# A change to a kernel

A Trainium2 kernel in raw Bass. Each change is traced through the code before it is run; then its result is given, and at the end why.

## The inputs

From the reference program:

~~~python
D_MODEL = 1024
BATCH = 1
SEQ = 256
DEPTH = 2
GRID_W = 64
CTX_LEN = 256
HEAD_DIM = 64
A_Q_HEADS = 8
A_KV_HEADS = 2
B_HEADS = 4
B_KEY_DIM = 128
B_VAL_DIM = 128
HGRN_CHUNK = 32
C_HEADS = 16
NA_ROWS = 8
NA_COLS = 16
D_FF = 2816
CONV_W = 3
ROPE_THETA = 10000.0
Q_BLOCK = 128
EPS = 1e-6
ATTN_SCALE = HEAD_DIM ** -0.5
HGRN_SCALE = B_KEY_DIM ** -0.5
N_EVEN = (DEPTH + 1) // 2
N_ODD = DEPTH // 2
A_Q_W = A_Q_HEADS * HEAD_DIM
A_KV_W = A_KV_HEADS * HEAD_DIM
B_K_W = B_HEADS * B_KEY_DIM
B_V_W = B_HEADS * B_VAL_DIM
EVEN_IN_W = A_Q_W + 2 * A_KV_W + 3 * B_K_W + 2 * B_V_W
EVEN_SPLITS = (A_Q_W, A_Q_W + A_KV_W, A_Q_W + 2 * A_KV_W, A_Q_W + 2 * A_KV_W + B_K_W,
               A_Q_W + 2 * A_KV_W + 2 * B_K_W, A_Q_W + 2 * A_KV_W + 3 * B_K_W,
               A_Q_W + 2 * A_KV_W + 3 * B_K_W + B_V_W)
EVEN_OUT_W = A_Q_W + B_V_W
C_W = C_HEADS * HEAD_DIM
CHUNK = 64
N_BRANCH = 3
POOL_GROUPS = 4
POOL_GW = 128
POOL_W = POOL_GROUPS * POOL_GW
ML_HEADS = 4
ML_DH = 128
def setup_inputs(seed=0):
    out = dict(first_inputs(seed))
    for name, value in second_inputs(seed + 1).items():
        if name != "x":
            out[name + "_2"] = value
    return out
def setup_inputs(seed=0):
    import zlib
    import numpy as np
    out = dict(_drawn_inputs(seed))
    spreads = {}
    factors = {'even_q_norm': 3.875,
     'even_k_norm': 3.469,
     'odd_rpb': 4.942,
     'ml_b_i_2': 64.0,
     'moe_b_router_2': 6.178,
     'ml_norm_g_2': 3.133}
    for name, (base, spread) in spreads.items():
        noise = np.random.default_rng([zlib.crc32(name.encode()), seed]).standard_normal(out[name].shape)
        drawn = base * np.exp(spread * noise) if base else spread * noise
        out[name] = __import__('jax').numpy.asarray(drawn.astype(out[name].dtype))
    for name, factor in factors.items():
        out[name] = (out[name] * factor).astype(out[name].dtype)
    return out
~~~

## The kernel

This version passes the check below. Parts that the changes do not touch are left out, as marked.

~~~python
import numpy as np
import concourse.bass as bass
from concourse import mybir
from contextlib import ExitStack
P = 128
D, T, TC = 1024, 256, 512
KT = D // P
DEPTH = 2
A_HEADS, A_KV, DH = 8, 2, 64
B_HEADS, DK = 4, 128
C_HEADS = 16
GRID_W, NA_ROWS, NA_COLS = 64, 8, 16
D_FF, FT = 2816, 2816 // P
POOL_WINDOWS = (2, 4, 8, 16)
ML_HEADS, FOX_HEADS = 4, 8
# ... lines 16 to 18 left out
NEG = -1e30
CAP = 96
# ... lines 21 to 23 left out
MOD_A = 8
# ... lines 25 to 33 left out
def columns(parts):
    at, out = 0, {}
    for name, width in parts:
        out[name] = at
        at += width
# ... lines 39 to 45 stand in the diff
                 + [(f"n{i}_{l}", KT) for l in range(DEPTH) for i in range(4)]
                 + [("q_norm", 1), ("k_norm", 1), ("out_norm", 1)]
# ... lines 48 to 54 left out
def build(nc, dram, out):
    f32, u8, u32 = mybir.dt.float32, mybir.dt.uint8, mybir.dt.uint32
    ALU, ACT, AX = mybir.AluOpType, mybir.ActivationFunctionType, mybir.AxisListType
# ... lines 58 to 60 left out
    for name, n, _ in STAGES:
# ... lines 62 to 66 left out
    with ctx:
# ... lines 68 to 70 left out
        def S(name):
            if name not in sems:
                sems[name] = ctx.enter_context(nc.semaphore(name))
            return sems[name]
        ring = sb("ring", [P, NSLOT, SLOT])
        X = sb("X", [P, KT, TC])
        H = sb("H", [P, KT, TC])
        Y = sb("Y", [P, KT, TC])
        MIX = sb("MIX", [P, KT, TC])
        PROJ = sb("PROJ", [P, 12288])
        VT = sb("VT", [P, 2560])
        SC = sb("SC", [P, 2048])
        PR = sb("PR", [P, 2, TC])
        PTB = sb("PTB", [P, 2, TC])
# ... lines 85 to 88 left out
        MOD = sb("MOD", [P, DEPTH, 48, 2])
        AB = sb("AB", [P, 4, KT, 2])
        fst = sb("fst", [P, FIRST["_end"]])
        cs = MIX[:, 6, 0:32 * KT].rearrange("p (k c) -> p k c", c=32)
        stat = sb("stat", [P, 16])
        DEC = sb("DEC", [P, 16])
        ST = sb("ST", [P, B_HEADS, P])
        rows = sb("rows", [16, 6, T])
        qw = sb("qw", [P, 1])
        acol = sb("acol", [P, 2, ML_HEADS])
# ... lines 99 to 104 left out
        B = [ctx.enter_context(nc.psum_tensor(f"bank{i}", [P, 512], f32)) for i in range(8)]
        def C(name, width):
            return cst[:, CONSTS[name]:CONSTS[name] + width]
        def W(name, width):
            return par[:, PARAMS[name]:PARAMS[name] + width]
        ident, mean_d, mean_dk, mean_dh = C("ident", P), C("mean_d", P), C("mean_dk", P), C("mean_dh", P)
        ones = C("ones", P)
        eps = C("eps", 1)
        nsel = C("nsel", 12)
# ... lines 114 to 117 left out
        lin_free = S("lin_free")
        class Chain:
            def __init__(self, eng, name):
                self.eng, self.sem, self.n, self.off = eng, S(name), 0, 0
            def __call__(self, ins):
                self.n += 1
                ins.then_inc(self.sem, 1)
# ... lines 125 to 131 left out
        for name, _, _ in STAGES:
            tile_base[name] = tb
# ... lines 134 to 140 stand in the diff
        Q1 = PROJ[:, 0:2048].rearrange("p (k t) -> p k t", t=T)
        V1 = PROJ[:, 6144:10240].rearrange("p (k n) -> p k n", n=D)
        AV = VT[:, 0:512].rearrange("p (k n) -> p k n", n=P)
        BI = VT[:, 512:2560].rearrange("p (k n) -> p k n", n=512)
        P2 = PROJ[:, 0:24 * T].rearrange("p (k t) -> p k t", t=T)
# ... lines 146 to 176 stand in the diff
        def mod_u(n):
# ... lines 178 to 187 stand in the diff
            return MIX[:, 4 + h, T:TC]
# ... lines 189 to 210 left out
        SELW = Y[:, 5, 0:2 * CAP].rearrange("p (j n) -> p j n", n=CAP)
        SELT = Y[0:CAP, 6, 0:T]
        MW = flat(Y[:, 0:3, :]).rearrange("p (h t) -> p h t", h=ML_HEADS)
        MP = flat(Y[:, 3:6, :]).rearrange("p (h t) -> p h t", h=ML_HEADS)
        MH = flat(Y[:, 6:8, :]).rearrange("p (h t) -> p h t", h=ML_HEADS)
# ... lines 216 to 264 left out
        def _(pe):
# ... lines 266 to 281 left out
            def mod_turn(n):
                pe.wait_ge(S("mod_row"), n + 1)
                for t in range(2):
                    mm = pe.matmul(B[5][:, 4 * n + 2 * t:4 * n + 2 * t + 2], MROW[:, n % 2, t * P:(t + 1) * P],
                                   fst[:, FIRST["sel"]:FIRST["sel"] + 2], start=True, stop=True)
                mm.then_inc(S("mod_t"), 1)
            def mod_step(n):
                mod_unit(n)
                if n > MOD_A:
                    mod_turn(n - 1)
# ... lines 292 to 338 left out
            def down(name, width, late):
                h = hid(width)
                with pe.Fori(0, 16 // NSLOT) as it:
                    for j in range(NSLOT // 2):
                        if j == 0:
                            pe.wait_ge(S(late[0]), late[1] - late[2] * (FT - FT // 2))
                        down_tile(base[name] + 2 * j, tile_base[name] + j, j % 2, h, width, FT // 2, it, late=late)
            def gate_tile(l, i):
                w = ring[:, slot_of(base[f"gates{l}"] + i // 2), :].rearrange("p (k n) -> p k n", n=2 * P)
                if i % 2 == 0:
# ... lines 349 to 409 stand in the diff
                    if i >= 2:
                        pe.wait_ge(S("gqa_rt"), i - 1)
                    pe.matmul(B[4 + 2 * (i % 2)][:, 0:TC], mean_dh, MIX[:, i, :], start=True, stop=True).then_inc(S("gqa_ms"), 1)
# ... lines 413 to 469 left out
            def pool(l):
                wg = W(f"w_grp{l}", 4 * P).rearrange("p (g n) -> p g n", n=P)
                pe.wait_ge(S("pool_d"), 4 * l + 4)
                for g in range(4):
                    mm = pe.matmul(B[4 + g // 2][:, (g % 2) * T:(g % 2 + 1) * T], wg[:, g, :], P2[:, g, :], start=True, stop=True)
# ... lines 475 to 499 stand in the diff
                    w = unit(u)[:, 0:12 * P].rearrange("p (b k n) -> p b k n", b=3, n=P)
                    for b, src in enumerate((mix_pool, mix_ml, mix_fox)):
# ... lines 502 to 608 left out
            u0, t0 = base["proj0"], tile_base["proj0"]
# ... lines 610 to 614 left out
                tm_unit(u0 + 11 + j, t0 + 22 + 4 * j, 4)
# ... lines 616 to 622 stand in the diff
            pe.wait_ge(S("hg_mix"), 4)
            wout("wout0", MIX, TC)
# ... lines 625 to 633 left out
            for j in range(4):
                fm_unit(u0 + 4 + j, t0 + 8 + 2 * j, H, TC)
            for j in range(4):
# ... lines 637 to 643 stand in the diff
            pairs("up1", T, ("norm6_out", 0, 1))
            down("down1", T, ("ffn_hid", 2 * FT + 2, 1))
            norm(7, T)
            for l in range(DEPTH):
                norm(8 + 2 * l, T)
                u0, t0 = base[f"tproj{l}"], tile_base[f"tproj{l}"]
# ... lines 650 to 662 stand in the diff
                branch(l)
                wout(f"twout{l}", H[:, :, T:TC], T, ("merged", 8 * l, 1))
# ... lines 665 to 673 left out
        def _(act):
# ... lines 675 to 701 left out
            def conv_ffn(l, width):
# ... lines 703 to 705 left out
                def pair(j, it):
                    act.wait_ge(unit_done, it * NSLOT + (u0 + j + 1))
                    act.wait_ge(S("ffn_hid"), it * NSLOT + (l * FT + j + 1))
                    for t in range(2):
                        col = lambda w: cw[:, bass.ds(it * (4 * NSLOT) + 4 * (t * FT + j) + w, 1)]
                        mm = act.activation(CONV[:, j % 2, t, 0:width], B[(t0 + 2 * j + t) % 4][:, 0:width], ACT.Identity,
                                            bias=col(3), scale=col(1))
# ... lines 713 to 722 left out
            def mod_row(n):
                act.wait_ge(unit_done, mod_u(n) + 1)
                if n >= 2:
                    act.wait_ge(S("mod_t"), n - 1)
                act.activation(MROW[:, n % 2, :], mod_bank(n), ACT.Copy).then_inc(S("mod_row"), 1)
            def gate_tile(l, g):
                if g % 2 == 0:
# ... lines 730 to 764 stand in the diff
                    act.activation(MIX[:, i, :], proj0(i), ACT.Square).then_inc(S("gqa_sq"), 1)
                if i >= 1:
# ... lines 767 to 769 left out
                    act.activation(GRT[(i - 1) % 2], B[4 + 2 * ((i - 1) % 2)][:, 0:TC], ACT.Sqrt, bias=eps).then_inc(S("gqa_rt"), 1)
# ... lines 771 to 780 left out
            def hgrn_early(i):
                if i == 0:
                    act.wait_ge(lin_free, tile_base["proj0"] + 34 + 4)
                    hgrn_keys(0)
                elif i in (2, 4, 6):
                    soft_part(0, i // 2 - 1)
# ... lines 787 to 805 left out
            def hgrn_norm():
                act.wait_ge(S("hg_done"), 2)
                for h in range(B_HEADS):
                    act.activation(H[:, h, :], B[4 + h][:, :], ACT.Square).then_inc(S("hg_sq"), 1)
                for h in range(B_HEADS):
                    act.wait_ge(S("hg_ms"), h + 1)
                    act.activation(SCv[:, h, :], B[h][:, :], ACT.Sqrt, bias=eps).then_inc(S("hg_rt"), 1)
            def gate_rows(l):
# ... lines 814 to 816 left out
                step(act.activation(rows[0:12, 1, :], rows[0:12, 1, :], ACT.Exp, scale=-1.0))
                act.activation(rows[0:12, 1, :], rows[0:12, 1, :], ACT.Ln, bias=1.0).then_inc(S("ml_ln"), 1)
# ... lines 819 to 833 stand in the diff
                et = 0 if e is None else e * (2 * ET + KT)
# ... lines 835 to 977 left out
        def _(dve):
# ... lines 979 to 1008 left out
            def mod_factors(l, i0, i1):
# ... lines 1010 to 1012 left out
                for i in range(i0, i1):
                    row, pre = FACTORS[i]
                    w = W(f"n{i}_{l}", KT).unsqueeze(2).to_broadcast([P, KT, 2])
                    if pre:
                        ins = dve.scalar_tensor_tensor(out=AB[:, i, :, :], in0=MOD[:, l, row:row + KT, :], scalar=1.0, in1=w,
                                                       op0=ALU.add, op1=ALU.mult)
                    else:
                        ins = dve.tensor_tensor(AB[:, i, :, :], MOD[:, l, row:row + KT, :], w, ALU.mult)
                    step(ins)
            def attention(l):
# ... lines 1023 to 1051 stand in the diff
                for i in range(7):
                    if i < 6:
# ... lines 1054 to 1056 left out
                        dve.scalar_tensor_tensor(out=proj0(i), in0=proj0(i), scalar=qw[:, 0:1] if i < 4 else W("k_norm", 1),
                                                 in1=r, op0=ALU.mult, op1=ALU.mult).then_inc(S("gqa_n"), 1)
# ... lines 1059 to 1061 left out
                        step(dve.tensor_tensor(tmp, B[5 + 2 * ((i - 1) % 2)][:, 0:T], C("sin", T), ALU.mult))
                        step(dve.tensor_tensor(lat, lat, C("cos", T), ALU.mult))
# ... lines 1064 to 1070 left out
            def sums(d, h):
                o, g = (HB[:, h, :], HZ[d][:, h, :]) if d == 0 else (HB[:, h, ::-1], HZ[d][:, h, ::-1])
                ins = dve.tensor_tensor_scan(o, C("reset", TC), g, 0.0, ALU.mult, ALU.add)
                if h == B_HEADS - 1:
                    step(ins)
            def hgrn_early(i):
                if i == 3:
                    dve.wait_ge(lin_free, tile_base["proj0"] + 10 + 4)
                    dve.tensor_scalar(HQ, HQ, float(DK) ** -0.5, None, ALU.mult).then_inc(S("hg_q"), 1)
                elif i == 12:
                    log_forget(0)
                elif 14 <= i < 14 + B_HEADS:
                    sums(0, i - 14)
# ... lines 1084 to 1105 left out
                def products(i):
                    m = LEVELS[i]
                    dve.wait_ge(S("hg_e"), d * (nl - 1) + i)
                    xq, xk = split(HX[i % 3], m)
                    dve.tensor_tensor(xq, xq, split(HQ, m)[0], ALU.mult)
                    dve.tensor_tensor(xk, xk, split(HK, m)[1], ALU.mult).then_inc(S("hg_x"), 1)
# ... lines 1112 to 1180 left out
            def causal_conv(l):
                w = W(f"ml_conv{l}", 32)
                for i in range(8):
                    dve.wait_ge(S("ml_c"), 8 * l + i + 1)
                    u = B[(tile_base[f"tproj{l}"] + 4 + i) % 4]
                    for s in range(1, 4):
                        o = P2[:, 4 + i, s:T]
                        ins = dve.scalar_tensor_tensor(out=o, in0=u[:, 0:T - s], scalar=w[:, 4 * i + 3 - s:4 * i + 4 - s], in1=o,
# ... lines 1189 to 1191 left out
                    ins.then_inc(S("ml_cv"), 1)
            def gate_rows(l):
# ... lines 1194 to 1197 left out
                step(dve.tensor_tensor_scan(bsum, C("ones_row", T)[0:12], z, 0.0, ALU.mult, ALU.add))
# ... lines 1199 to 1235 stand in the diff
                    dve.wait_ge(unit_done, base[f"branch{l}"] + j + 1)
                    dst = (H[:, j, T:TC], PSC[:, 2 * (j % 2), :], PSC[:, 2 * (j % 2) + 1, :])
                    for b in range(3):
                        if j == 0:
                            dve.wait_ge(S("gates_on"), 3 * l + b + 1)
                        dve.tensor_tensor(dst[b], B[(t0 + 3 * j + b) % 4][:, 0:T], G2[:, 8 * b + j, :], ALU.mult).then_inc(lin_free, 1)
                    dve.wait_ge(lin_free, t0 + 3 * j + 3 + 4)
                    step(dve.tensor_tensor(dst[0], dst[0], dst[1], ALU.add))
                    dve.tensor_tensor(dst[0], dst[0], dst[2], ALU.add).then_inc(S("merged"), 1)
            def add_out(name, t0, k, bank, wait):
                dve.wait_ge(unit_done, wait)
                dve.tensor_tensor(X[:, k, 0:T], X[:, k, 0:T], B[bank][:, 0:T], ALU.add).then_inc(lin_free, 1)
# ... lines 1248 to 1326 left out
            for l in range(DEPTH):
# ... lines 1328 to 1333 stand in the diff
                name = f"twout{l}"
# ... lines 1335 to 1379 left out
        def _(pool):
# ... lines 1381 to 1397 left out
            def window_means(l):
                pool.wait_ge(lin_free, tile_base[f"tproj{l}"] + 4 + 4)
                for g, w in enumerate(POOL_WINDOWS):
                    src, s, n = P2[:, g, :], 1, 0
                    while s < w:
# ... lines 1403 to 1405 left out
                        src, s, n = dst, 2 * s, n + 1
                    step(pool.tensor_tensor(PSC[:, 2, :], src, C("rcount", 4 * T)[:, g * T:(g + 1) * T], ALU.mult))
                    step(pool.tensor_tensor(P2[:, g, :], PSC[:, 2, :], P2[:, g, :], ALU.subtract))
# ... lines 1409 to 1422 stand in the diff
            for l in range(DEPTH):
                window_means(l)
    return nc
def constants():
    c = np.zeros((P, CONSTS["_end"]), np.float32)
    def put(name, a):
        c[0:a.shape[0], CONSTS[name]:CONSTS[name] + a.shape[1]] = a
# ... lines 1430 to 1443 left out
    ang = np.concatenate([(t // GRID_W)[None, :].astype(np.float32) * freq[:, None],
                          (t % GRID_W)[None, :].astype(np.float32) * freq[:, None]]).astype(np.float32)
# ... lines 1446 to 1452 stand in the diff
    put("ones_row", np.ones((P, T)))
# ... lines 1454 to 1465 left out
def layout(x):
# ... lines 1467 to 1485 left out
    out["proj0"] = tiles(np.concatenate([aq, *kk, bq, bf, bb, bg, bi, av, av], axis=1))
    out["proj1"] = tiles(f["odd_w_qkv"][0])
    out["wout0"], out["wout1"] = tiles(f["even_w_out"][0]), tiles(f["odd_w_out"][0])
    mods = np.concatenate([tiles(f["w_mod"][l]) for l in range(DEPTH)])
# ... lines 1490 to 1509 left out
    def put(name, a):
        p[0:a.shape[0], PARAMS[name]:PARAMS[name] + a.shape[1]] = a
# ... lines 1512 to 1534 left out
    put("q_norm", np.tile(f["even_q_norm"][0], 2)[:, None])
    put("k_norm", np.tile(f["even_k_norm"][0], 2)[:, None])
# ... lines 1537 to 1546 left out
    dx = c[None, :] - c[:, None] + NA_COLS - 1
# ... lines 1548 to 1554 stand in the diff
    from concourse.bass_utils import run_bass_kernel_spmd
    arrays = layout(inputs)
    nc = bacc.Bacc("TRN2", target_bir_lowering=False, num_devices=1)
    dram = {n: nc.dram_tensor("in_" + n, a.shape, mybir.dt.from_np(a.dtype), kind="ExternalInput").ap() for n, a in arrays.items()}
# ... lines 1559 to 1563 left out
~~~

## The check

Each version is built for the chip and then run in the instruction-level simulator with its race detector on. The run must end, and the outputs must be finite and agree with the reference within bounds. A version can fail by a data race, a semaphore race, a deadlock, NaN or inf, wrong values, a read of memory that it has not written, or a refusal by the build. The simulator fills memory that was never written with NaN and refuses most reads of bytes that still belong to an earlier tile.

## Change 1, to the kernel above

~~~diff
--- before.py
+++ after.py
@@ -39,7 +39,7 @@
     out["_end"] = at
     return out
 CONSTS = columns([("ident", P), ("mean_d", P), ("mean_dk", P), ("mean_dh", P), ("ones", P), ("swap", P),
-                  ("cos", T), ("sin", T), ("reset", TC), ("causal_add", P), ("causal_mul", P), ("nsel", 12),
+                  ("cos", T), ("sin", T), ("reset", TC), ("causal_add", 2 * P), ("causal_mul", P), ("nsel", 12),
                   ("rcount", 4 * T), ("ones_row", T), ("iota", CAP), ("eps", 1)])
 FIRST = columns([("c", KT * 2), ("sel", 2)])
 PARAMS = columns([(f"b_mod{l}", 48) for l in range(DEPTH)]
@@ -134,7 +134,9 @@
             tb += ntiles[name]
         def slot_of(u):
             return u % NSLOT
-        BIAS = PROJ[:, 22 * TC:24 * TC].rearrange("p (h n) -> p h n", h=2)
+        BIAS = PROJ[:, 20 * TC:24 * TC].rearrange("p (s n) -> p s n", n=TC)
+        def bias_slot(v):
+            return BIAS[:, (v + 2) % 4, :]
         def proj0(i):
             return PROJ[:, i * TC:(i + 1) * TC]
         K1 = PROJ[:, 2048:6144].rearrange("p (k t) -> p k t", t=TC)
@@ -146,31 +148,47 @@
         G2 = PROJ[:, 24 * T:48 * T].rearrange("p (k t) -> p k t", t=T)
         V2 = VT[:, 0:2048].rearrange("p (k n) -> p k n", n=D)
         BR = rows[0:12, 3, :]
-        ATT = []
-        for h in range(A_HEADS):
-            lo = DH * (h % 2)
-            g = h // (A_HEADS // A_KV)
+        ATT, ATT_OUT = [], []
+        for hp in range(A_HEADS // 2):
+            g = 2 * hp // (A_HEADS // A_KV)
             for qt in range(4):
-                q = proj0(h // 2)[lo:lo + DH, qt * P:(qt + 1) * P]
                 kt = range(4) if qt < 2 else range(2, 4)
-                k = proj0(4 + g)[lo:lo + DH, kt[0] * P:(kt[-1] + 1) * P]
-                ATT.append((0, h, qt, q, k, [AV[:, j, g * DH:(g + 1) * DH] for j in kt],
-                            MIX[lo:lo + DH, h // 2, qt * P:(qt + 1) * P]))
-        for h in range(C_HEADS):
-            lo = DH * (h % 2)
-            for qt in range(2):
-                ATT.append((1, h, qt, Q1[lo:lo + DH, h // 2, qt * P:(qt + 1) * P], K1[lo:lo + DH, h // 2, :],
-                            [V1[:, j, h * DH:(h + 1) * DH] for j in range(4)],
-                            MIX[lo:lo + DH, h // 2, qt * P:(qt + 1) * P]))
+                for lo in (0, DH):
+                    q = proj0(hp)[lo:lo + DH, qt * P:(qt + 1) * P]
+                    k = proj0(4 + g)[lo:lo + DH, kt[0] * P:(kt[-1] + 1) * P]
+                    ATT.append((0, 2 * hp + lo // DH, qt, q, k, [AV[:, j, g * DH:(g + 1) * DH] for j in kt]))
+                ATT_OUT.append(MIX[:, hp, qt * P:(qt + 1) * P])
+        for qt in range(2):
+            for hp in range(C_HEADS // 2):
+                for lo in (0, DH):
+                    h = 2 * hp + lo // DH
+                    ATT.append((1, h, qt, Q1[lo:lo + DH, hp, qt * P:(qt + 1) * P], K1[lo:lo + DH, hp, :],
+                                [V1[:, j, h * DH:(h + 1) * DH] for j in range(4)]))
+                ATT_OUT.append(MIX[:, hp, qt * P:(qt + 1) * P])
         for l in range(DEPTH):
-            for h in range(FOX_HEADS):
-                lo = DH * (h % 2)
+            for hp in range(FOX_HEADS // 2):
                 for qt in range(2):
-                    ATT.append((2 + l, h, qt, P2[lo:lo + DH, 16 + h // 2, qt * P:(qt + 1) * P],
-                                P2[lo:lo + DH, 20 + h // 2, 0:(qt + 1) * P],
-                                [V2[:, j, 512 + h * DH:512 + (h + 1) * DH] for j in range(qt + 1)],
-                                MIX[lo:lo + DH, 4 + h // 2, T + qt * P:T + (qt + 1) * P]))
+                    for lo in (0, DH):
+                        h = 2 * hp + lo // DH
+                        ATT.append((2 + l, h, qt, P2[lo:lo + DH, 16 + hp, qt * P:(qt + 1) * P],
+                                    P2[lo:lo + DH, 20 + hp, 0:(qt + 1) * P],
+                                    [V2[:, j, 512 + h * DH:512 + (h + 1) * DH] for j in range(qt + 1)]))
+                    ATT_OUT.append(MIX[:, 4 + hp, T + qt * P:T + (qt + 1) * P])
         att_of = [[u for u in range(len(ATT)) if ATT[u][0] == l] for l in range(4)]
+        def pairs_to(l):
+            return (att_of[l][-1] + 1) // 2
+        def score_bank(l, u):
+            return B[u % 4 if l == 1 else u % 2]
+        def turn_bank(l, u):
+            return B[(4 if l == 1 else 2) + u % 2]
+        def fox_bias(h, qt):
+            return X[:, h, T:TC] if qt else MIX[:, h // 2, T + (h % 2) * P:T + (h % 2 + 1) * P]
+        def prob(l, u):
+            if u % 4 < 2:
+                return PR[:, u % 4, :]
+            return H[:, 2 + u % 4, :] if l == 0 else Y[:, u % 4 - 2, :]
+        def biased(l, u, nk):
+            return SC[:, (u % 4) * TC:(u % 4) * TC + nk] if l == 1 else H[:, 4 + u % 4, T:T + nk]
         MROW = MIX[:, 7, :].rearrange("p (s t) -> p s t", s=2)
         def mod_bank(n):
             return B[4 + 2 * (n % 2) if n < MOD_A else 4][:, 0:2 * P]
@@ -178,10 +196,18 @@
             return base["mod_a"] + n if n < MOD_A else base["mod_b"] + n - MOD_A
         def mods_at(i):
             n = 48 - MOD_A
-            return range(MOD_A + n * i // 32, MOD_A + n * (i + 1) // 32) if i < 32 else ()
+            return range(MOD_A + n * i // 16, MOD_A + n * (i + 1) // 16) if i < 16 else ()
+        EARLY_G = 8
         def gates_at(i):
-            n = 2 * FOX_HEADS
-            return range(24 * i // n, 24 * (i + 1) // n) if i < n else ()
+            n = FOX_HEADS
+            late = 24 - EARLY_G
+            return range(EARLY_G + late * i // n, EARLY_G + late * (i + 1) // n) if i < n else ()
+        def gates_in_ml(i):
+            return (i,) if i < EARLY_G else ()
+        def gate_bank(i):
+            return B[6 + i % 2 if i < EARLY_G else 4 + i % 2]
+        def ml_bank(what, h):
+            return B[{"bc": 4, "s": 0, "nd": 2}[what] + h % 2]
         def mix_ml(h):
             return MIX[:, h, 0:T]
         def mix_fox(h):
@@ -349,61 +375,68 @@
                     unit(base[f"gates{l}"] + i // 2)
                 pe.wait_ge(lin_free, tile_base[f"gates{l}"] + i + 3)
                 for k in range(KT):
-                    mm = pe.matmul(B[4 + i % 2][:, 0:T], w[:, k, (i % 2) * P:(i % 2 + 1) * P], H[:, k, 0:T], start=k == 0, stop=k == KT - 1)
+                    mm = pe.matmul(gate_bank(i)[:, 0:T], w[:, k, (i % 2) * P:(i % 2 + 1) * P], H[:, k, 0:T], start=k == 0, stop=k == KT - 1)
                 mm.then_inc(S("gate_mm") if i % 2 == 0 else unit_done, 1)
             def attention(l):
                 us = att_of[l]
                 n0 = us[0]
-                def scores(u):
-                    _, h, qt, q, k, v, _ = ATT[u]
-                    if u >= n0 + 2:
-                        pe.wait_ge(S("att_exp"), u - 1)
-                    if l == 1 and qt == 0:
-                        pe.wait_ge(S(f"bias{h % 2}_in"), 16 * (h // 2 + 1))
-                    s, nk = B[u % 2], len(v) * P
-                    mm = pe.matmul(s[:, 0:nk], q, k, start=True, stop=l == 0)
-                    if l == 1:
-                        mm = pe.matmul(s[:, 0:T], ident, BIAS[:, h % 2, qt * T:(qt + 1) * T], start=False, stop=True)
-                    if l >= 2:
-                        pe.matmul(s[:, 0:nk], nsel[0:12, ML_HEADS + h:ML_HEADS + h + 1].to_broadcast([12, P]), BR[:, 0:nk], start=False, stop=False)
-                        mm = pe.matmul(s[:, qt * P:nk], ident, C("causal_add", P), start=False, stop=True)
-                    mm.then_inc(S("att_s"), 1)
+                def scores(p):
+                    for u in (2 * p, 2 * p + 1):
+                        if l == 0 and u >= n0 + 2:
+                            pe.wait_ge(S("att_exp"), u - 1)
+                        if l == 1 and u >= n0 + 4:
+                            pe.wait_ge(S("att_m"), u - 3)
+                        if l >= 2 and u >= n0 + 2:
+                            pe.wait_ge(S("att_m"), u - 1)
+                    for u in (2 * p, 2 * p + 1):
+                        _, _, _, q, k, v = ATT[u]
+                        pe.matmul(score_bank(l, u)[:, 0:len(v) * P], q, k, start=True, stop=True).then_inc(S("att_s"), 1)
                 def turn(u):
                     pe.wait_ge(S("att_p"), u + 1)
                     if u >= n0 + 2:
                         pe.wait_ge(S("att_ptc"), u - 1)
                     for j in range(len(ATT[u][5])):
-                        mm = pe.transpose(B[2 + u % 2][:, j * P:(j + 1) * P], PR[:, u % 2, j * P:(j + 1) * P], ident)
+                        mm = pe.transpose(turn_bank(l, u)[:, j * P:(j + 1) * P], prob(l, u)[:, j * P:(j + 1) * P], ident)
                     mm.then_inc(S("att_t"), 1)
-                def values(u):
-                    v = ATT[u][5]
-                    pe.wait_ge(S("att_ptc"), u + 1)
-                    if u >= n0 + 2:
-                        pe.wait_ge(S("att_oc"), u - 1)
-                    lo = DH * (ATT[u][1] % 2)
-                    for j in range(len(v)):
-                        mm = pe.matmul(B[6 + u % 2][lo:lo + DH, 0:P], v[j], PTB[:, u % 2, j * P:(j + 1) * P],
-                                       start=j == 0, stop=j == len(v) - 1)
+                def values(p):
+                    pe.wait_ge(S("att_ptc"), 2 * p + 2)
+                    if p >= n0 // 2 + 2:
+                        pe.wait_ge(S("att_oc"), p - 1)
+                    n = len(ATT[2 * p][5])
+                    for j in range(n):
+                        for u in (2 * p, 2 * p + 1):
+                            lo = DH * (u % 2)
+                            mm = pe.matmul(B[6 + p % 2][lo:lo + DH, 0:P], ATT[u][5][j], PTB[:, u % 2, j * P:(j + 1) * P],
+                                           start=j == 0, stop=j == n - 1)
                     mm.then_inc(S("att_o"), 1)
-                n = len(us)
-                for i in range(n + 3):
+                p0, n = n0 // 2, len(us) // 2
+                for i in range(n + 2):
+                    mods = mods_at(i) if l == 0 else ()
+                    if i >= 2:
+                        values(p0 + i - 2)
                     if i < n:
-                        scores(us[i])
-                    if l == 0:
-                        for m in mods_at(i)[:1]:
-                            mod_step(m)
-                        if i == 32:
-                            mod_turn(47)
-                    if 2 <= i < n + 2:
-                        turn(us[i - 2])
+                        scores(p0 + i)
+                    for m in mods[:1]:
+                        mod_step(m)
                     if l >= 2:
                         for g in gates_at(i):
                             gate_tile(l - 2, g)
-                    if i >= 3:
-                        values(us[i - 3])
-                    if l == 0:
-                        for m in mods_at(i)[1:]:
+                    if l == 0 and i == n:
+                        mod_turn(47)
+                    if 1 <= i <= n:
+                        turn(us[2 * i - 2])
+                        for m in mods[1:2]:
                             mod_step(m)
+                        turn(us[2 * i - 1])
+                    for m in mods[1 if i == 0 else 2:]:
+                        mod_step(m)
+            def fox_rows(l):
+                pe.wait_ge(S("ml_bm"), l + 1)
+                for h in range(FOX_HEADS):
+                    if h >= 4:
+                        pe.wait_ge(S("fox_dm"), FOX_HEADS * l + h - 3)
+                    pe.matmul(B[4 + h % 4][:, 0:T], nsel[0:12, ML_HEADS + h:ML_HEADS + h + 1].to_broadcast([12, P]), BR[:, 0:T],
+                              start=True, stop=True).then_inc(S("fox_br"), 1)
             def gqa_step(i):
                 if i < 6:
                     pe.wait_ge(S("gqa_sq"), i + 1)
@@ -475,25 +508,53 @@
                 mm.then_inc(S("pool_mm"), 1)
             def mlstm(l):
                 pe.wait_ge(S("ml_rows"), l + 1)
+                pe.wait_ge(S("fox_dm"), FOX_HEADS * (l + 1))
                 for j in range(2):
                     mm = pe.transpose(B[4][:, ML_HEADS * j:ML_HEADS * (j + 1)], rows[0:4, 4, j * P:(j + 1) * P], ident[0:4, 0:4])
                 mm.then_inc(S("ml_at"), 1)
-                for h in range(ML_HEADS):
+                def rows_out(h):
                     if h == 0:
                         pe.wait_ge(S("ml_acol"), l + 1)
-                    pe.matmul(B[4 + h][:, 0:T], nsel[0:4, h:h + 1].to_broadcast([4, P]), rows[0:4, 5, :], start=True, stop=True)
-                    pe.matmul(B[4 + h][:, T:TC], nsel[0:4, h:h + 1].to_broadcast([4, P]), rows[0:4, 2, :], start=True, stop=True).then_inc(S("ml_bc"), 1)
-                    pe.matmul(B[h][:, 0:T], P2[:, 8 + h, 0:P], P2[:, 4 + h, :], start=True, stop=True)
-                    pe.matmul(B[h][:, T:T + P], P2[:, 8 + h, P:T], P2[:, 4 + h, P:T], start=True, stop=True).then_inc(S("ml_s"), 1)
-                for h in range(ML_HEADS):
+                    if h >= 2:
+                        pe.wait_ge(S("ml_w"), ML_HEADS * l + h - 1)
+                    b = ml_bank("bc", h)
+                    pe.matmul(b[:, 0:T], nsel[0:4, h:h + 1].to_broadcast([4, P]), rows[0:4, 5, :], start=True, stop=True)
+                    pe.matmul(b[:, T:TC], nsel[0:4, h:h + 1].to_broadcast([4, P]), rows[0:4, 2, :], start=True, stop=True).then_inc(S("ml_bc"), 1)
+                def scores(h):
+                    if h >= 2:
+                        pe.wait_ge(S("ml_p"), ML_HEADS * l + h - 1)
+                    b = ml_bank("s", h)
+                    pe.matmul(b[:, 0:T], P2[:, 8 + h, 0:P], P2[:, 4 + h, :], start=True, stop=True)
+                    pe.matmul(b[:, T:T + P], P2[:, 8 + h, P:T], P2[:, 4 + h, P:T], start=True, stop=True).then_inc(S("ml_s"), 1)
+                def sums(h):
                     pe.wait_ge(S("ml_p"), ML_HEADS * l + h + 1)
+                    if h >= 2:
+                        pe.wait_ge(S("ml_h"), ML_HEADS * l + h - 1)
+                    b = ml_bank("nd", h)
                     for col, left in ((0, lambda j: V2[:, j, h * P:(h + 1) * P]), (T, lambda j: ones)):
-                        pe.matmul(B[h][:, col:col + T], left(0), MP[:, h, 0:T], start=True, stop=False)
-                        mm = pe.matmul(B[h][:, col + P:col + T], left(1), MP[:, h, T:T + P], start=False, stop=True)
+                        pe.matmul(b[:, col:col + T], left(0), MP[:, h, 0:T], start=True, stop=False)
+                        mm = pe.matmul(b[:, col + P:col + T], left(1), MP[:, h, T:T + P], start=False, stop=True)
                     mm.then_inc(S("ml_nd"), 1)
-                for h in range(ML_HEADS):
+                def means(h):
                     pe.wait_ge(S("ml_sq"), ML_HEADS * l + h + 1)
-                    pe.matmul(B[4 + h][:, 0:T], mean_dk, MW[:, h, 0:T], start=True, stop=True).then_inc(S("ml_ms"), 1)
+                    if h >= 2:
+                        pe.wait_ge(S("ml_rt"), ML_HEADS * l + h - 1)
+                    pe.matmul(ml_bank("bc", h)[:, 0:T], mean_dk, MW[:, h, 0:T], start=True, stop=True).then_inc(S("ml_ms"), 1)
+                rows_out(0)
+                scores(0)
+                rows_out(1)
+                scores(1)
+                for i in range(ML_HEADS + 4):
+                    for g in gates_in_ml(i):
+                        gate_tile(l, g)
+                    if 2 + i < ML_HEADS:
+                        rows_out(2 + i)
+                    if i < ML_HEADS:
+                        sums(i)
+                    if 2 + i < ML_HEADS:
+                        scores(2 + i)
+                    if 4 <= i:
+                        means(i - 4)
             def branch(l):
                 for j in range(KT):
                     u = base[f"branch{l}"] + j
@@ -616,7 +677,7 @@
             pe.wait_ge(S("gqa_rot"), 6)
             pe.wait_ge(lin_free, t0 + 34 + 4)
             attention(0)
-            pe.wait_ge(S("att_oc"), att_of[0][-1] + 1)
+            pe.wait_ge(S("att_oc"), pairs_to(0))
             hgrn(0)
             hgrn(1)
             hgrn_norm()
@@ -637,7 +698,7 @@
                 tm_unit(u0 + 8 + j, t0 + 16 + 4 * j, 4)
             pe.wait_ge(lin_free, t0 + 32 + 4)
             attention(1)
-            pe.wait_ge(S("att_oc"), att_of[1][-1] + 1)
+            pe.wait_ge(S("att_oc"), pairs_to(1))
             wout("wout1", MIX, T)
             norm(5, T)
             norm(6, T)
@@ -650,13 +711,14 @@
                 small_gates(l)
                 for j in range(12):
                     fm_unit(u0 + j, t0 + 2 * j, H, T)
+                fox_rows(l)
                 for j in range(4):
                     tm_unit(u0 + 12 + j, t0 + 24 + 2 * j, 2)
                 pe.wait_ge(lin_free, tile_base[f"gates{l}"] + 4)
                 mlstm(l)
                 pe.wait_ge(S("ml_mix"), 4 * l + 4)
                 attention(2 + l)
-                pe.wait_ge(S("att_oc"), att_of[2 + l][-1] + 1)
+                pe.wait_ge(S("att_oc"), pairs_to(2 + l))
                 pe.wait_ge(lin_free, tile_base[f"gates{l}"] + 24 + 4)
                 pool(l)
                 pe.wait_ge(S("pool_mix"), 4 * l + 4)
@@ -730,35 +792,46 @@
                     act.wait_ge(S("gate_mm"), 12 * l + g // 2 + 1)
                 else:
                     act.wait_ge(unit_done, base[f"gates{l}"] + g // 2 + 1)
-                act.activation(G2[:, g, :], B[4 + g % 2][:, 0:T], ACT.Copy).then_inc(lin_free, 1)
+                act.activation(G2[:, g, :], gate_bank(g)[:, 0:T], ACT.Copy).then_inc(lin_free, 1)
             def attention(l):
                 us = att_of[l]
                 n0 = us[0]
                 def exps(u):
                     nk = len(ATT[u][5]) * P
                     act.wait_ge(S("att_m"), u + 1)
-                    if u >= n0 + 2:
-                        act.wait_ge(S("att_t"), u - 1)
-                    act.activation(PR[:, u % 2, 0:nk], B[u % 2][:, 0:nk], ACT.Exp, bias=stat[:, u % 4:u % 4 + 1],
+                    if u >= n0 + 4:
+                        act.wait_ge(S("att_t"), u - 3)
+                    src = score_bank(l, u)[:, 0:nk] if l == 0 else biased(l, u, nk)
+                    act.activation(prob(l, u)[:, 0:nk], src, ACT.Exp, bias=stat[:, u % 4:u % 4 + 1], scale=1.0 if l == 0 else -1.0,
                                    accum_out=stat[:, 4 + u % 4:5 + u % 4]).then_inc(S("att_exp"), 1)
                 def turned(u):
                     nk = len(ATT[u][5]) * P
                     act.wait_ge(S("att_t"), u + 1)
                     if u >= n0 + 2:
-                        act.wait_ge(S("att_o"), u - 1)
-                    act.activation(PTB[:, u % 2, 0:nk], B[2 + u % 2][:, 0:nk], ACT.Copy).then_inc(S("att_ptc"), 1)
-                for i in range(len(us) + 1):
-                    if i < len(us):
-                        exps(us[i])
+                        act.wait_ge(S("att_o"), u // 2)
+                    act.activation(PTB[:, u % 2, 0:nk], turn_bank(l, u)[:, 0:nk], ACT.Copy).then_inc(S("att_ptc"), 1)
+                n = len(us) // 2
+                for i in range(n + 1):
+                    if i < n:
+                        exps(us[2 * i])
+                        exps(us[2 * i + 1])
                     if l == 0:
-                        for m in mods_at(i):
+                        for m in mods_at(i)[:1]:
                             mod_row(m)
-                        hgrn_early(i)
+                        hgrn_early(2 * i)
                     if l >= 2:
                         for g in gates_at(i):
                             gate_tile(l - 2, g)
                     if i >= 1:
-                        turned(us[i - 1])
+                        turned(us[2 * i - 2])
+                    if l == 0:
+                        for m in mods_at(i)[1:2]:
+                            mod_row(m)
+                    if i >= 1:
+                        turned(us[2 * i - 1])
+                    if l == 0:
+                        for m in mods_at(i)[2:]:
+                            mod_row(m)
             def gqa_step(i):
                 if i < 6:
                     act.wait_ge(lin_free, tile_base["proj0"] + i + 1 + 4)
@@ -819,15 +892,26 @@
                 act.wait_ge(S("ml_bm"), l + 1)
                 act.activation(rows[0:4, 2, :], rows[0:4, 2, :], ACT.Exp, scale=-1.0).then_inc(S("ml_rows"), 1)
             def mlstm(l):
-                for h in range(ML_HEADS):
+                def weights(h):
                     act.wait_ge(S("ml_w"), ML_HEADS * l + h + 1)
                     act.activation(MW[:, h, :], MW[:, h, :], ACT.Exp).then_inc(S("ml_e"), 1)
-                for h in range(ML_HEADS):
+                def square(h):
                     act.wait_ge(S("ml_h"), ML_HEADS * l + h + 1)
                     act.activation(MW[:, h, 0:T], MH[:, h, :], ACT.Square).then_inc(S("ml_sq"), 1)
-                for h in range(ML_HEADS):
+                def rms(h):
                     act.wait_ge(S("ml_ms"), ML_HEADS * l + h + 1)
-                    act.activation(MP[:, h, 0:T], B[4 + h][:, 0:T], ACT.Sqrt, bias=eps).then_inc(S("ml_rt"), 1)
+                    act.activation(MP[:, h, 0:T], ml_bank("bc", h)[:, 0:T], ACT.Sqrt, bias=eps).then_inc(S("ml_rt"), 1)
+                weights(0)
+                weights(1)
+                for i in range(ML_HEADS + 4):
+                    if 2 + i < ML_HEADS:
+                        weights(2 + i)
+                    for g in gates_in_ml(i):
+                        gate_tile(l, g)
+                    if 2 <= i < ML_HEADS + 2:
+                        square(i - 2)
+                    if 4 <= i:
+                        rms(i - 4)
             def swiglu(name, width, e=None):
                 u0, t0 = base[name], tile_base[name]
                 eu = 0 if e is None else e * PER_E
@@ -1023,29 +1107,43 @@
                 us = att_of[l]
                 def maxima(u):
                     dve.wait_ge(S("att_s"), u + 1)
-                    nk = len(ATT[u][5]) * P
-                    dve.tensor_reduce(stat[:, u % 4:u % 4 + 1], B[u % 2][:, 0:nk], AX.X, ALU.max, negate=True)\
-                       .then_inc(S("att_m"), 1)
+                    _, h, qt, _, _, v = ATT[u]
+                    nk = len(v) * P
+                    s, top = score_bank(l, u)[:, 0:nk], stat[:, u % 4:u % 4 + 1]
+                    if l == 0:
+                        ins = dve.tensor_reduce(top, s, AX.X, ALU.max, negate=True)
+                    else:
+                        if l == 1:
+                            i = u - us[0]
+                            dve.wait_ge(S(f"bias{i % 4}_in"), 16 * (i // 4 + 1))
+                        added = bias_slot(u - us[0]) if l == 1 else fox_bias(h, qt)
+                        ins = dve.tensor_tensor_reduce(biased(l, u, nk), s, added, -1.0, 3e38, ALU.add, ALU.min, top)
+                    ins.then_inc(S("att_m"), 1)
                 def normalise(u):
                     nk = len(ATT[u][5]) * P
                     dve.wait_ge(S("att_exp"), u + 1)
                     step(dve.reciprocal(stat[:, 8 + u % 4:9 + u % 4], stat[:, 4 + u % 4:5 + u % 4]))
-                    dve.tensor_scalar(PR[:, u % 2, 0:nk], PR[:, u % 2, 0:nk], stat[:, 8 + u % 4:9 + u % 4], None, ALU.mult)\
-                       .then_inc(S("att_p"), 1)
-                def store(u):
-                    dve.wait_ge(S("att_o"), u + 1)
-                    lo = DH * (ATT[u][1] % 2)
-                    dve.tensor_copy(ATT[u][6], B[6 + u % 2][lo:lo + DH, 0:P]).then_inc(S("att_oc"), 1)
-                n = len(us)
-                for i in range(n + 4):
-                    if i < n:
-                        maxima(us[i])
+                    p = prob(l, u)[:, 0:nk]
+                    dve.tensor_scalar(p, p, stat[:, 8 + u % 4:9 + u % 4], None, ALU.mult).then_inc(S("att_p"), 1)
+                def store(p):
+                    dve.wait_ge(S("att_o"), p + 1)
+                    dve.tensor_copy(ATT_OUT[p], B[6 + p % 2][:, 0:P]).then_inc(S("att_oc"), 1)
+                p0, n = us[0] // 2, len(us) // 2
+                for i in range(n + 3):
+                    if l >= 1 and i < n:
+                        maxima(us[2 * i])
+                        maxima(us[2 * i + 1])
                     if 1 <= i <= n:
-                        normalise(us[i - 1])
-                    if i >= 4:
-                        store(us[i - 4])
+                        normalise(us[2 * i - 2])
+                        normalise(us[2 * i - 1])
+                    if l == 0 and i < n:
+                        maxima(us[2 * i])
+                        maxima(us[2 * i + 1])
+                    if i >= 3:
+                        store(p0 + i - 3)
                     if l == 0:
-                        hgrn_early(i)
+                        hgrn_early(2 * i)
+                        hgrn_early(2 * i + 1)
             def gqa_prep():
                 step(dve.tensor_scalar(qw[:, :], W("q_norm", 1), float(DH) ** -0.5, None, ALU.mult))
                 tmp = SC[:, 0:T]
@@ -1199,37 +1297,56 @@
                 step(dve.tensor_tensor(a, rows[0:4, 0, :], bsum[0:4], ALU.subtract))
                 step(dve.tensor_tensor_scan(m, a, a, 0.0, ALU.max, ALU.max))
                 dve.tensor_tensor(rows[0:4, 2, :], bsum[0:4], m, ALU.add).then_inc(S("ml_bm"), 1)
+            def fox_biases(l):
+                for h in range(FOX_HEADS):
+                    dve.wait_ge(S("fox_br"), FOX_HEADS * l + h + 1)
+                    s = B[4 + h % 4]
+                    dve.tensor_tensor(fox_bias(h, 0), s[:, 0:P], C("causal_add", 2 * P)[:, P:], ALU.add)
+                    dve.tensor_tensor(fox_bias(h, 1), s[:, 0:T], C("causal_add", 2 * P), ALU.add).then_inc(S("fox_dm"), 1)
             def mlstm(l):
                 dve.wait_ge(S("ml_at"), l + 1)
                 dve.tensor_copy(acol[:, :, :], B[4][:, 0:2 * ML_HEADS].rearrange("p (a b) -> p a b", a=2)).then_inc(S("ml_acol"), 1)
                 dve.wait_ge(S("ml_acol"), l + 1)
-                for h in range(ML_HEADS):
+                def weights(h):
                     dve.wait_ge(S("ml_bc"), ML_HEADS * l + h + 1)
-                    dve.tensor_copy(MH[:, h, :], B[4 + h][:, T:TC])
-                    dve.tensor_scalar(MW[:, h, 0:T], B[4 + h][:, 0:T], acol[:, 0, h:h + 1], 0.0, ALU.add, ALU.min)
-                    dve.tensor_scalar(MW[:, h, T:T + P], B[4 + h][:, P:T], acol[:, 1, h:h + 1], 0.0, ALU.add, ALU.min)\
+                    b = ml_bank("bc", h)
+                    dve.tensor_copy(MH[:, h, :], b[:, T:TC])
+                    dve.tensor_scalar(MW[:, h, 0:T], b[:, 0:T], acol[:, 0, h:h + 1], 0.0, ALU.add, ALU.min)
+                    dve.tensor_scalar(MW[:, h, T:T + P], b[:, P:T], acol[:, 1, h:h + 1], 0.0, ALU.add, ALU.min)\
                        .then_inc(S("ml_w"), 1)
-                for h in range(ML_HEADS):
+                def products(h):
                     dve.wait_ge(S("ml_e"), ML_HEADS * l + h + 1)
                     dve.tensor_tensor(MW[:, h, 0:P], MW[:, h, 0:P], C("causal_mul", P), ALU.mult)
                     step(dve.tensor_tensor(MW[:, h, T:T + P], MW[:, h, T:T + P], C("causal_mul", P), ALU.mult))
                     dve.wait_ge(S("ml_s"), ML_HEADS * l + h + 1)
-                    dve.scalar_tensor_tensor(out=MP[:, h, :], in0=B[h][:, 0:T + P], scalar=float(DK) ** -0.5, in1=MW[:, h, :],
+                    dve.scalar_tensor_tensor(out=MP[:, h, :], in0=ml_bank("s", h)[:, 0:T + P], scalar=float(DK) ** -0.5, in1=MW[:, h, :],
                                              op0=ALU.mult, op1=ALU.mult).then_inc(S("ml_p"), 1)
-                for h in range(ML_HEADS):
+                def divide(h):
                     dve.wait_ge(S("ml_nd"), ML_HEADS * l + h + 1)
-                    step(dve.scalar_tensor_tensor(out=MH[:, h, :], in0=B[h][:, T:TC], scalar=-1.0, in1=MH[:, h, :],
+                    b = ml_bank("nd", h)
+                    step(dve.scalar_tensor_tensor(out=MH[:, h, :], in0=b[:, T:TC], scalar=-1.0, in1=MH[:, h, :],
                                                   op0=ALU.mult, op1=ALU.min))
-                    step(dve.tensor_tensor(MW[:, h, 0:T], B[h][:, T:TC], MH[:, h, :], ALU.min))
+                    step(dve.tensor_tensor(MW[:, h, 0:T], b[:, T:TC], MH[:, h, :], ALU.min))
                     step(dve.reciprocal(MW[:, h, 0:T], MW[:, h, 0:T]))
-                    dve.scalar_tensor_tensor(out=MH[:, h, :], in0=B[h][:, 0:T], scalar=-1.0, in1=MW[:, h, 0:T],
+                    dve.scalar_tensor_tensor(out=MH[:, h, :], in0=b[:, 0:T], scalar=-1.0, in1=MW[:, h, 0:T],
                                              op0=ALU.mult, op1=ALU.mult).then_inc(S("ml_h"), 1)
-                for h in range(ML_HEADS):
+                def scale(h):
                     dve.wait_ge(S("ml_rt"), ML_HEADS * l + h + 1)
                     step(dve.reciprocal(MP[:, h, 0:T], MP[:, h, 0:T]))
                     step(dve.scalar_tensor_tensor(out=MH[:, h, :], in0=MH[:, h, :], scalar=W(f"ml_g{l}", 4)[:, h:h + 1],
                                                   in1=MP[:, h, 0:T], op0=ALU.mult, op1=ALU.mult))
                     dve.tensor_tensor(mix_ml(h), MH[:, h, :], P2[:, 12 + h, :], ALU.mult).then_inc(S("ml_mix"), 1)
+                weights(0)
+                weights(1)
+                for i in range(ML_HEADS + 4):
+                    if i < ML_HEADS:
+                        products(i)
+                    if 2 + i < ML_HEADS:
+                        weights(2 + i)
+                    if 1 <= i < ML_HEADS + 1:
+                        divide(i - 1)
+                    if 4 <= i:
+                        scale(i - 4)
             def branch(l):
                 t0 = tile_base[f"branch{l}"]
                 for j in range(KT):
@@ -1328,6 +1445,7 @@
                 plain_norm(8 + 2 * l, W(f"mix_g{l}", KT), H, S(f"norm{8 + 2 * l}_out"))
                 gate_rows(l)
                 causal_conv(l)
+                fox_biases(l)
                 mlstm(l)
                 attention(2 + l)
                 branch(l)
@@ -1409,14 +1527,15 @@
                     pool.sem_inc(S("pool_d"), 1)
             pool.sem_inc(S("ffn_hid"), 2)
             pool.dma_start(SC[:, :], dram["level_masks"]).then_inc(S("masks_in"), 16)
-            for h in range(2):
-                pool.dma_start(BIAS[:, h, :], dram["bias"][h]).then_inc(S(f"bias{h}_in"), 16)
+            for v in range(2):
+                pool.dma_start(bias_slot(v), dram["bias"][v]).then_inc(S(f"bias{v % 4}_in"), 16)
             residual(1, TC)
             conv_ffn(0, TC)
             residual(3, TC)
-            for h in range(2, C_HEADS):
-                pool.wait_ge(S("att_s"), att_of[1][0] + 2 * (h - 1))
-                pool.dma_start(BIAS[:, h % 2, :], dram["bias"][h]).then_inc(S(f"bias{h % 2}_in"), 16)
+            for v in range(2, 2 * C_HEADS):
+                if v >= 4:
+                    pool.wait_ge(S("att_m"), att_of[1][0] + v - 3)
+                pool.dma_start(bias_slot(v), dram["bias"][v]).then_inc(S(f"bias{v % 4}_in"), 16)
             residual(5, T)
             conv_ffn(1, T)
             residual(7, T)
@@ -1446,7 +1565,7 @@
     put("cos", np.cos(ang)[i % half])
     put("sin", np.sin(ang)[i % half])
     put("reset", np.broadcast_to((np.arange(TC) % P != 0).astype(np.float32), (P, TC)))
-    put("causal_add", np.where(i[None, :] <= i[:, None], 0.0, NEG))
+    put("causal_add", np.concatenate([np.zeros((P, P)), np.where(i[None, :] <= i[:, None], 0.0, NEG)], axis=1))
     put("causal_mul", (i[:, None] <= i[None, :]).astype(np.float32))
     put("nsel", -np.eye(12))
     put("rcount", np.broadcast_to(np.concatenate([1.0 / np.minimum(t + 1, w) for w in POOL_WINDOWS])[None, :], (P, 4 * T)))
@@ -1548,7 +1667,9 @@
     inside = (c[None, :] >= start[:, None]) & (c[None, :] < start[:, None] + NA_COLS)
     bias = np.full((C_HEADS, T, T), NEG, np.float32)
     bias[:, inside] = f["odd_rpb"][0][:, dy[inside], dx[inside]]
-    out["bias"] = np.ascontiguousarray(bias.reshape(C_HEADS, 2, P, T).transpose(0, 2, 1, 3)).reshape(C_HEADS, P, 2 * T)
+    padded = np.zeros((2, C_HEADS, P, TC), np.float32)
+    padded[:, :, :, 0:T] = bias.reshape(C_HEADS, 2, P, T).transpose(1, 0, 2, 3)
+    out["bias"] = padded.reshape(2 * C_HEADS, P, TC)
     return out
 def kernel(**inputs):
     import concourse.bacc as bacc
~~~

### Trace

1. Hunks in order.
- Constants: `causal_add` grows from P to 2P columns (512 bytes a partition).
- `BIAS`: four TC-wide slots at PROJ 10240..12287, rotated by `(v + 2) % 4`.
- `ATT` is ordered in head pairs, with one `ATT_OUT` per pair. New helpers place scores, turns, probabilities and biased scores.
- `mods_at` runs over 16 steps. Gates split into 8 early ones (banks 6/7) and 16 late ones (banks 4/5).
- PE: paired attention, `fox_rows`, pipelined `mlstm`. `att_o` and `att_oc` now count pairs.
- ACT and DVE: matching orders, `tensor_tensor_reduce`, `fox_biases`.
- Pool: 32 bias loads on four semaphores. Host: padded bias.

2. Do the bias slots hit live data? Q1, K1 and V1 end at 10240, so the slots are free of them. proj0 tiles 20 and 21 do lie under slots 0 and 1, and the FFN hidden (22 tiles of TC, if `hid` sits at PROJ 0) would too. v=0 and v=1 go to slots 2 and 3, the old range 22*TC..24*TC. v=2 and v=3 go to slots 0 and 1 and are issued only after `residual(3, TC)`, behind the FFN output. For v=4 the wait is `att_m >= n0+1`, so the maxima that read slot 2 are done. For v=31 it is n0+28, covering local u=27. Each `bias{v % 4}_in` is waited as 16*(i//4+1), and load v+4 comes after load v was consumed, so no two loads on one semaphore overlap.

3. Is the bias order right? Layer 1 runs qt outside and h inside, so index 16*qt+h. `transpose(1, 0, 2, 3)` gives the same order, and columns T..TC are zeros, as context scores had no bias. Values agree.

4. The new reduce: `ins = dve.tensor_tensor_reduce(biased(l, u, nk), s, added, -1.0, 3e38, ALU.add, ALU.min, top)`. Read as -(s+added) with a min seeded by 3e38, `top` is minus the row maximum; ACT then takes exp(-1*out + top), the right softmax. Masked entries are about +1e30 and give exp of -1e30, which is 0. One input is PSUM and one SBUF, which VectorE allows. The Trainium skill does not state this call's argument order, so a build risk remains there.

5. Fox bias. For qt=0 the addend is `causal_add` columns P..2P, the mask; for qt=1 it is zeros then mask. The nsel matmul supplies -BR as before. Destinations are X[:, 0..7, T:TC] and MIX[:, 0..3, T:TC]. `mix_ml` uses columns 0:T, fox outputs use MIX rows 4..7, and the tail's printed X additions use 0:T. PE passes `fox_dm` 8(l+1) before `mlstm`, and DVE's later maxima wait on `att_s` behind it, so the write is ordered before the read. `fox_rows` reuses banks from h=4 with `fox_dm` at h-3, which matches bank 4+h%4.

6. Probability and biased slots, mod 4. For u=2i, `exps` waits `att_t >= u-3`, so turn(u-4) is complete. DVE overwrites `biased` slot u%4 only after iteration i-1 normalised u-4, which waited on its exp. The accumulators in `stat` follow the same chain. In layer 1 SC is four times 512, exactly 2048. In the tail H[:, 4..7, T:T+nk] fits with nk at most 256, while gates read H[:, k, 0:T]. Y[:, 0:2] overlays MW: the last MW reads are PE `means`, and ACT's `rms` waited on `ml_ms` for all four before any later exp. For layer 0, H rows 4 and 5 are written after PE passed `lin_free` t0+38. Whether HK, HB or HX lie in H rows 4 and 5 during attention is in left-out lines.

7. Attention order, layer 0. PE at trip i: values(i-2), scores(i), one mod, turn(2i-2), a mod, turn(2i-1), the rest.
- ACT: two exps, one mod row, turned(2i-2), mod row, turned(2i-1), the rest. DVE: normalise previous pair, maxima, store(i-3).
- Trip 0: mods 8 and 9; PE uses `mods[1 if i == 0 else 2:]`, so neither is skipped.
- Trip 2: values(0) waits `att_ptc` 2, set in ACT trip 1; turned(2) in ACT trip 1 does not exist yet, and in trip 2 it needs `att_o` 1, already issued by PE.
- Trip 15 takes mods 45..47, and `mod_turn(47)` comes at trip 16 after ACT's row 47. Values(15) is trip 17, store(15) is DVE trip 18. No cycle.

8. Does halving the ACT trips drop hgrn work? ACT calls only even numbers 0..32. The printed branches are 0, 2, 4, 6; the lines after them are left out. DVE calls every number 0..37, including 3, 12 and 14..17.

9. Are paired value groups unsafe in one bank? Both use B[6+p%2], with start=True on partitions 0..63 and 64..127. Under the Trainium skill's PSUM page, `first_mm` clears only the quadrants written, so the two open groups are independent. Even u always has lo=0, as every layer has an even count. Bank reuse waits `att_oc >= p-1`, covering store(p-2).

10. Score banks. Layer 1 uses four with `att_m >= u-3`; the tail uses two with `att_m >= u-1`; layer 0 keeps `att_exp` because ACT still reads PSUM there. Turn banks 4/5 in layer 1 do not meet values in 6/7.

11. `mlstm` by hand. rows_out(2) into B[4] waits `ml_w` 1; scores(2) into B[0] waits `ml_p` 1; sums(2) into B[2] waits `ml_h` 1, whose instruction is divide(0)'s last bank read. means(0) into B[4] follows `ml_p` 3, and DVE ran weights(2) before products(2).
- Cycle? Gate 2 on PE needs ACT's gate 0, which sits after weights(2), needing DVE weights(2), needing rows_out(2), issued in PE trip 0. Gate 7 needs gate 5 in ACT trip 5; means(3) needs square(3) and rms(1), also trip 5. It drains.

12. Bank handover: gate 9 waits `lin_free` tb+12, so gates 0..7 are evacuated before values use 6/7. Gate 8 enters bank 4 after `ml_mix`, which follows rms. G2 at PROJ 6144..12287 is clear of P2, and its ring units are still consumed in stage order.

13. Weighing. No printed line fails. The riskiest new access is the early bias slots against FFN storage, closed by the `residual(3, TC)` position for v=2 and v=3. What remains is the unseen hgrn overlay on H and any hidden odd ACT steps (a race or hang), and the reduce call's signature. The forecast is a pass.

Verdict before the run: it passes the check (chance of passing: 71 in 100).

### Result

The version passed the check. It also gave the right result on a Trainium2 chip.

## Why change 1 passed

A near version deadlocked:

~~~text
DeadlockException: Deadlock detected!
simulate(): machine quiescent with 62 timeline(s) still parked — deadlock:
  core 0 I-12067: parked on SemWait { wait: SyncWait { sync_type: semaphore, id: 236, ant_name: Some("norm1_scaled"), wait_mode: sem_ge_imm, wait_value: Some(2), wait_reg: None }, receive_overhead_ns: 35 }
  core 0 I-12421: parked on SemWait { wait: SyncWait { sync_type: semaphore, id: 104, ant_name: Some("unit_done"), wait_mode: sem_ge_reg, wait_value: None, wait_reg: Some("SP_tmp_154") }, receive_overhead_ns: 0 }
[cut]
~~~

From that version to this one:

~~~diff
--- before.py
+++ after.py
@@ -184,4 +184,8 @@
         def fox_bias(h, qt):
             return X[:, h, T:TC] if qt else MIX[:, h // 2, T + (h % 2) * P:T + (h % 2 + 1) * P]
+        def prob(l, u):
+            if u % 4 < 2:
+                return PR[:, u % 4, :]
+            return H[:, 2 + u % 4, :] if l == 0 else Y[:, u % 4 - 2, :]
         def biased(l, u, nk):
             return SC[:, (u % 4) * TC:(u % 4) * TC + nk] if l == 1 else H[:, 4 + u % 4, T:T + nk]
@@ -393,5 +397,5 @@
                         pe.wait_ge(S("att_ptc"), u - 1)
                     for j in range(len(ATT[u][5])):
-                        mm = pe.transpose(turn_bank(l, u)[:, j * P:(j + 1) * P], PR[:, u % 2, j * P:(j + 1) * P], ident)
+                        mm = pe.transpose(turn_bank(l, u)[:, j * P:(j + 1) * P], prob(l, u)[:, j * P:(j + 1) * P], ident)
                     mm.then_inc(S("att_t"), 1)
                 def values(p):
@@ -796,8 +800,8 @@
                     nk = len(ATT[u][5]) * P
                     act.wait_ge(S("att_m"), u + 1)
-                    if u >= n0 + 2:
-                        act.wait_ge(S("att_t"), u - 1)
+                    if u >= n0 + 4:
+                        act.wait_ge(S("att_t"), u - 3)
                     src = score_bank(l, u)[:, 0:nk] if l == 0 else biased(l, u, nk)
-                    act.activation(PR[:, u % 2, 0:nk], src, ACT.Exp, bias=stat[:, u % 4:u % 4 + 1], scale=1.0 if l == 0 else -1.0,
+                    act.activation(prob(l, u)[:, 0:nk], src, ACT.Exp, bias=stat[:, u % 4:u % 4 + 1], scale=1.0 if l == 0 else -1.0,
                                    accum_out=stat[:, 4 + u % 4:5 + u % 4]).then_inc(S("att_exp"), 1)
                 def turned(u):
@@ -1120,6 +1124,6 @@
                     dve.wait_ge(S("att_exp"), u + 1)
                     step(dve.reciprocal(stat[:, 8 + u % 4:9 + u % 4], stat[:, 4 + u % 4:5 + u % 4]))
-                    dve.tensor_scalar(PR[:, u % 2, 0:nk], PR[:, u % 2, 0:nk], stat[:, 8 + u % 4:9 + u % 4], None, ALU.mult)\
-                       .then_inc(S("att_p"), 1)
+                    p = prob(l, u)[:, 0:nk]
+                    dve.tensor_scalar(p, p, stat[:, 8 + u % 4:9 + u % 4], None, ALU.mult).then_inc(S("att_p"), 1)
                 def store(p):
                     dve.wait_ge(S("att_o"), p + 1)
~~~

The place most easily broken is the layer 0 loop where ACT's exps, the mod rows and PE's turns interlock. PE issues `turn(us[2 * i - 2])`, then `mod_step` of the second mod, then `turn(us[2 * i - 1])`. That step runs `mod_turn(n - 1)`, which waits for the trip's first `mod_row`. ACT issues that row only after both exps.

The near version has two PR slots, so its exps wait `att_t >= u - 1`. At trip 1, `mods_at(1)` is 10, 11, 12. `exps(3)` waits `att_t >= 2`, that is `turn(1)`. PE stands before `turn(1)` in `mod_step(11)`, whose `mod_turn(10)` waits `mod_row >= 11`; ACT gives that after `exps(3)`. This cycle holds on every schedule.

Here `prob` has four slots and the wait is `act.wait_ge(S("att_t"), u - 3)`. `exps(3)` has none, and at trip i `exps(2i+1)` needs only `turn(2i-3)`, issued a trip earlier.

The message shows only `norm1_scaled` and `unit_done` waits before its cut; it does not name `att_t` or `mod_row`. They are likely downstream waiters. The deciding rule, in-order issue on each engine's stream against these waits, comes from the code.

The version passed both the simulator and the chip.

The trace in hindsight. Step 7 came nearest: it ran PE and ACT trips and ended with "No cycle", which is true, but it tested values against turned and never `mod_turn` against the exps. Step 6 read `att_t >= u-3` only as protection of the slots, not as what lets ACT reach `mod_row`. Step 13 named the bias slots as the riskiest access, not this interlock.

Steps 6 and 8 rested on left-out lines for the H overlay and for any later `hgrn_early` branches, step 2 on `hid` and `residual`, and step 4 on a reading of the call's arguments. The check and the chip result settle those doubts for this version.

To carry over. When a loop is regrouped so that one engine issues two items before a shared side task, check each slot-reuse wait against where the other engine issues the releasing instruction relative to that side task; here two slots close a cycle and four open it.
